# A change to a kernel

A Trainium2 kernel in raw Bass. Each change is traced through the code before it is run; then its result is given, and at the end why.

## The inputs

From the reference program:

~~~python
D_MODEL = 1024
BATCH = 1
SEQ = 256
DEPTH = 2
N_BRANCH = 4
ROPE_THETA = 500000.0
NORM_EPS = 1e-6
NEG_INF = -1e30
QBLOCK = 128
MAX_POS_OFFSET = 1024
A_GROUPS = 4
A_GROUP_DIM = 64
A_WIDTH = A_GROUPS * A_GROUP_DIM
A_CHUNK = 128
B_HEADS = 4
B_HEAD_DIM = 64
B_WIDTH = B_HEADS * B_HEAD_DIM
B_ROT_DIM = B_HEAD_DIM // 4
MOBA_BLOCK = 256
MOBA_TOPK = 3
MOBA_QCHUNK = 64
C_HEADS = 4
C_Q_RANK = 192
C_KV_RANK = 128
C_NOPE_DIM = 64
C_ROPE_DIM = 32
C_V_DIM = 64
C_QK_DIM = C_NOPE_DIM + C_ROPE_DIM
C_WIDTH = C_HEADS * C_V_DIM
D_WIDTH = 256
D_CONV = 31
FFN_DIM = 2816
N_EXPERTS = 8
TOP_K = 2
EXPERT_DIM = 1408
EXPERT_ROWS = 512
N_DENSE = (DEPTH + 1) // 2
N_MOE = DEPTH // 2
GATE_COLS = N_BRANCH * D_MODEL
A_COLS = 2 * A_WIDTH
B_COLS = 3 * B_WIDTH
C_COLS = C_Q_RANK + C_KV_RANK + C_ROPE_DIM
D_COLS = 2 * D_WIDTH
IN_COLS = GATE_COLS + A_COLS + B_COLS + C_COLS + D_COLS
kernel_name = 'hybrid_gated_gmlp_moba_mla_conv_moe_trunk'
~~~

The reference program's inputs, by name, type and shape:

~~~text
x: float32 [1, 256, 1024]
positions: int32 [1, 256]
attn_norm: float32 [2, 1024]
ffn_norm: float32 [2, 1024]
w_in: float32 [2, 1024, 6240]
a_ln_g: float32 [2, 256]
a_ln_b: float32 [2, 256]
a_ws: float32 [2, 4, 128, 128]
a_bs: float32 [2, 4, 128]
b_qn: float32 [2, 64]
b_kn: float32 [2, 64]
c_cq_norm: float32 [2, 192]
c_ckv_norm: float32 [2, 128]
c_w_uq: float32 [2, 192, 384]
c_w_ukv: float32 [2, 128, 512]
c_qn: float32 [2, 96]
c_kn: float32 [2, 96]
d_conv_w: float32 [2, 31, 256]
d_conv_b: float32 [2, 256]
d_ln_g: float32 [2, 256]
d_ln_b: float32 [2, 256]
w_branch: float32 [2, 4, 256, 1024]
w_out: float32 [2, 1024, 1024]
ffn_w_gate: float32 [1, 1024, 2816]
ffn_w_up: float32 [1, 1024, 2816]
ffn_w_down: float32 [1, 2816, 1024]
moe_router: float32 [1, 1024, 8]
moe_router_b: float32 [1, 8]
moe_w_gate: float32 [1, 8, 1024, 1408]
moe_w_up: float32 [1, 8, 1024, 1408]
moe_w_down: float32 [1, 8, 1408, 1024]
~~~

## The kernel

This version passes the check below. Parts that the changes do not touch are left out, as marked.

~~~python
from contextlib import ExitStack
import numpy as np
import concourse.bass as bass
from concourse import mybir
F32 = mybir.dt.float32
F32R = mybir.dt.float32r
I32 = mybir.dt.int32
U32 = mybir.dt.uint32
ALU = mybir.AluOpType
ACT = mybir.ActivationFunctionType
AX_X = mybir.AxisListType.X
P = 128
D = 1024
T = 256
MT = T // P
KD = D // P
DEPTH = 2
NB = 4
BW = 256
HEADS = 4
HD = 64
B_ROT = 16
CQ, CKV, CR = 192, 128, 32
C_QK = HD + CR
D_CONV = 31
FFN = 2816
NE = 8
EDIM = 1408
GATES = NB * D
# ... lines 30 to 33 left out
A_U, A_V = 0, BW
B_Q, B_K, B_V = 2 * BW, 3 * BW, 4 * BW
C_Q = 5 * BW
C_R = C_Q + CQ + CKV
D_A = C_R + CR
D_G = D_A + BW
PIECE = 2048
HALF = PIECE // 2
RING = 3
ERING = 6
CHUNKS = [(D_A, 512), (C_Q, 352), (A_U, 512), (B_Q, 384), (B_Q + 384, 384)]
# ... lines 45 to 54 left out
FFN_BASE = MIX_PIECES
# ... lines 56 to 63 left out
def ffn_piece(kind, i, part=0):
    first = FFN_BASE if i == 0 else FFN_BASE + 4 + 6 * (i - 1)
# ... lines 66 to 75 left out
def piece_half(s):
    if s < GATE0:
        return 2 * CHUNKS[s // 2][1]
    return HALF // 2 if s < W0 and (s - GATE0) % 3 == 2 else HALF
def h_order(k):
    return [(m, g) for g in range(2) for m in range(MT)] if k == 0 else [(m, g) for m in range(MT) for g in range(2)]
# ... lines 82 to 94 left out
def expert_half(j):
    kind, st, part = ORDER[j]
    if kind != "d":
        return 2 * ESTEPS[st]
    return (ESTEPS[st] // P - 2) * D // 2 if part else D
INPUTS = ['x', 'positions', 'attn_norm', 'ffn_norm', 'w_in', 'a_ln_g', 'a_ln_b', 'a_ws', 'a_bs', 'b_qn', 'b_kn',
# ... lines 101 to 107 stand in the diff
        top = [base]
        def place(name, shape, dt=F32):
            n = 4 * int(np.prod(shape[1:]))
            t = nc.alloc_sbuf_tensor_at(name, shape, dt, offset=top[0])
            top[0] += (n + 31) // 32 * 32
            return t
        x = place("x", [P, MT, D])
        h = place("h", [P, MT * D])
        hTh = place("hTh", [P, KD, T], F32R)
        hTl = place("hTl", [P, KD, T], F32R)
# ... lines 118 to 120 left out
        whi = [place(f"whi{i}", [P, HALF], F32R) for i in range(PARTS)]
        wlo = [place(f"wlo{i}", [P, HALF], F32R) for i in range(PARTS)]
        ym = place("ym", [P, MT, D])
        gain = place("gain", [P, D])
        ident = place("ident", [P, P])
        tri384 = place("tri384", [P, 384])
        upper = place("upper", [P, P])
# ... lines 128 to 130 left out
        eps = place("eps", [P, 1])
# ... lines 132 to 143 left out
        posi = place("posi", [P, MT], I32)
# ... lines 145 to 147 left out
        stat = place("stat", [P, 64])
# ... lines 149 to 162 left out
        wsr = place("wsr", [P, 4, P])
        cwr = place("cwr", [P, BW])
        bgain = place("bgain", [P, 2, HD])
        cqkgain = place("cqkgain", [P, 2, C_QK])
        cngain = place("cngain", [P, CQ + CKV])
        again = place("again", [P, 2, BW])
        dcol = place("dcol", [P, 3, 2])
        abs_ = place("abs_", [P, 4])
# ... lines 171 to 224 left out
        ystage = gain
        yrows = nc.dram_tensor("yrows", (PASSES * P, D), F32).ap()
        ypass = yrows.rearrange("(e p) d -> e p d", p=P)
        tokrow = [[t[:, m, :].bitcast(F32) for m in range(MT)] for t in (htokh, htokl)]
        hm = h[:, :].rearrange("p (m d) -> p m d", m=MT)
        scr0, scr1 = h[:, 0:D], h[:, D:2 * D]
# ... lines 231 to 234 left out
        yTl = oTl[:, :, :, :].rearrange("p n k t -> p (n k) t")
        ysq = ym[:, :, :].rearrange("p m d -> p (m d)")
        cn = scr1[:, 0:MT * 320].rearrange("p (m c) -> p m c", m=MT)
        kc = scr1[:, 0:MT * HEADS * C_QK].rearrange("p (m c) -> p m c", m=MT)
# ... lines 239 to 245 stand in the diff
        hi_done, lo_done, w_used = sem("hi_done"), sem("lo_done"), sem("w_used")
        const_ready = sem("const_ready")
        pool_seq, dve_seq, act_seq = sem("pool_seq"), sem("dve_seq"), sem("act_seq")
        gain0_in, gain_in, gain_free = sem("gain0_in"), sem("gain_in"), sem("gain_free")
        param_in = sem("param_in")
        layer_done = sem("layer_done")
        x_new = sem("x_new")
        rms_root, rstd_ready, h_ready = sem("rms_root"), sem("rstd_ready"), sem("h_ready")
        hT_mm, hT_hi, hT_lo = sem("hT_mm"), sem("hT_hi"), sem("hT_lo")
# ... lines 255 to 297 left out
        class Piece:
            def __init__(self, first, i=0, per_round=0, experts=False):
                self.number = first + per_round * i
                self.first = first
                if experts:
                    j = first - MOE_BASE
                    self.slot = j % ERING
                    before = len([q for q in range(MOE_BASE) if (q + OFFSET) % RING == self.slot])
                    self.landed = 16 * (PASS_PIECES // ERING) * i + 16 * (before + j // ERING + 1)
                    self.raw = ering[self.slot]
                    self.depth = ERING
                else:
                    self.slot = (first + OFFSET) % RING
                    self.landed = (16 * (per_round // RING) * i
                                   + 16 * ((first - (self.slot - OFFSET) % RING) // RING + 1))
                    self.raw = ring[self.slot]
# ... lines 314 to 322 stand in the diff
        def split_lo(eng, pc, n=HALF, halves=(0, 1)):
            for hf in halves:
                eng.wait_ge(hi_done, 2 * pc.number + hf + 1)
                q = pc.part(hf)
                nc.vector.tensor_tensor(wlo[q][:, 0:n], pc.raw[:, hf * n:(hf + 1) * n],
                                        whi[q][:, 0:n].bitcast(F32), ALU.subtract).then_inc(lo_done, 1)
        def w_half(eng, pc, hf, n, cols):
            eng.wait_ge(lo_done, 2 * pc.number + hf + 1)
            q = pc.part(hf)
            return (whi[q][:, 0:n].rearrange("p (k c) -> p k c", c=cols),
                    wlo[q][:, 0:n].rearrange("p (k c) -> p k c", c=cols))
        def mm3(o, sh, sl, wh, wl, start, stop):
            nc.tensor.matmul(o, sh, wh, start=start, stop=False)
            nc.tensor.matmul(o, sh, wl, start=False, stop=False)
            return nc.tensor.matmul(o, sl, wh, start=False, stop=stop)
        def mixer_pieces(l):
            b = (MIX_PIECES + FPIECES) * l
            return [Piece(b + i) for i in range(MIX_PIECES)]
        def after_mixer(l, j):
            return Piece(FFN_BASE + j) if l == 0 else Piece(MOE_BASE + j, 0, PASS_PIECES, experts=True)
        n_chunk = len(CHUNKS)
# ... lines 344 to 352 stand in the diff
                dst = pc.raw[:, 0:k * cols].rearrange("p (k c) -> p k c", c=cols)
                sp.dma_start(dst, src).then_inc(raw_in[pc.slot], 16)
            def mixer_stream(l):
                pcs = mixer_pieces(l)
# ... lines 357 to 362 stand in the diff
                    g0 = D * n + 512 * c
                    for part in range(2):
                        fetch(pcs[gate_piece(j) + part], w[:, 4 * part:4 * part + 4, g0:g0 + 512], 4, 512)
                    wb = a['w_branch'][l, n].rearrange("(k p) n -> p k n", p=P)
                    fetch(pcs[branch_piece(j)], wb[:, :, 512 * c:512 * (c + 1)], 2, 512)
                wo = a['w_out'][l].rearrange("(k p) n -> p k n", p=P)
                for j in range(4):
                    fetch(pcs[W0 + j], wo[:, 2 * j:2 * j + 2, :], 2, D)
# ... lines 371 to 374 left out
            for i, n in enumerate(FWIDTHS):
# ... lines 376 to 387 left out
            def expert_stream(p, e):
                sp.wait_ge(lo_done, 2 * MOE_BASE)
                for j, (kind, st, part) in enumerate(ORDER):
                    n = ESTEPS[st]
                    pc = Piece(MOE_BASE + j, p, PASS_PIECES, experts=True)
                    if j == RING:
                        sp.wait_ge(layer_done, 2)
                    if kind == "d":
                        k0 = 512 // P * st + 2 * part
                        nk = n // P - 2 if part else 2
                        src = ed[bass.ds(e, 1), :, k0:k0 + nk, :].rearrange("e p k n -> (e p) k n")
                        fetch(pc, src, nk, D)
                    else:
                        w = eg if kind == "g" else eu
                        src = w[bass.ds(e, 1), :, 4 * part:4 * part + 4, 512 * st:512 * st + n]
                        fetch(pc, src.rearrange("e p k n -> (e p) k n"), 4, n)
            with sp.Fori(0, NE - 1) as p:
                expert_stream(p, p)
            sp.wait_ge(tab_ready, 1)
            last_pass = sp.value_load(lasti[0:1, 0:1], min_val=NE - 1, max_val=PASSES - 1)
            with sp.Fori(NE - 1, last_pass + 1) as p:
                e = sp.value_load(eidi[0:1, bass.ds(p, 1)], min_val=0, max_val=NE - 1)
                expert_stream(p, e)
            for c in range(2):
                for m in range(MT):
                    cols = slice(512 * c, 512 * (c + 1))
                    sp.wait_ge(sca_add, 2 * c + m + 1)
                    sp.dma_start(out[0, P * m:P * (m + 1), cols], x[:, m, cols]).then_inc(out_done, 16)
# ... lines 416 to 448 stand in the diff
            nc.gpsimd.memset(ones[:, :], 1.0)
            nc.gpsimd.memset(fold[:, :], 0.0)
            nc.gpsimd.memset(mean_w[:, :], 1.0 / BW)
            nc.gpsimd.memset(eps[:, :], EPS)
# ... lines 453 to 460 stand in the diff
            nc.gpsimd.affine_select(out=upper[:, :], in_=upper[:, :], compare_op=ALU.is_ge, fill=0.0, base=0,
# ... lines 462 to 468 stand in the diff
            pool.wait_ge(pool_seq, 5)
            nc.gpsimd.affine_select(out=fold[:, :], in_=fold[:, :], compare_op=ALU.not_equal, fill=1.0, base=0,
                                    pattern=[[-1, NE]], channel_multiplier=1).then_inc(pool_seq, 1)
            pool.wait_ge(pool_seq, 6)
            nc.gpsimd.affine_select(out=fold[:, :], in_=fold[:, :], compare_op=ALU.not_equal, fill=1.0, base=-NE,
                                    pattern=[[-1, NE]], channel_multiplier=1)
            nc.gpsimd.affine_select(out=before_e[:, :, :], in_=before_e[:, :, :], compare_op=ALU.is_gt, fill=0.0,
                                    base=0, pattern=[[1, NE], [-1, NE]], channel_multiplier=0).then_inc(iota_ready, 1)
            pool.dma_start(wr[:, :, :], a['moe_router'][0].rearrange("(k p) e -> p k e", p=P)).then_inc(router_in, 16)
            pool.dma_start(rbias[:, :], a['moe_router_b'][0:1, :].to_broadcast([P, NE])).then_inc(router_in, 16)
            pool.wait_ge(raw_in[Piece(9).slot], Piece(9).landed)
# ... lines 480 to 484 left out
            for e in range(NE - 1, PASSES):
                pool.dma_start(ypass[e].rearrange("p (k c) -> p k c", c=P),
                               ones[:, :].unsqueeze(1).to_broadcast([P, D // P, P])).then_inc(fill_in, 16)
# ... lines 488 to 493 left out
                                            bass.IndirectOffsetOnAxis(ap=trowi[:, c, m:m + 1], axis=0)
                                            ).then_inc(tokrow_in[MT * c + m], 16)
        @block.tensor
# ... lines 497 to 503 stand in the diff
                    for j in range(4):
                        last = nc.tensor.transpose(bank[h_bank(k, m, g)][:, P * j:P * (j + 1)],
# ... lines 506 to 512 stand in the diff
                for c in range(2):
                    last = nc.tensor.transpose(bank[6][:, 32 * c:32 * c + D_CONV], cwr[0:D_CONV, P * c:P * (c + 1)],
                                               ident[0:D_CONV, 0:D_CONV])
                last.then_inc(wprep_mm, 1)
            def c_latent_T(l):
                pe.wait_ge(cn_ready, l + 1)
                pe.wait_ge(zpad_ready, l + 1)
                for m in range(MT):
                    o = P * m
                    nc.tensor.transpose(bank[4][:, o:o + P], cn[:, m, 0:P], ident[:, :])
                    nc.tensor.transpose(bank[4][:, 256 + o:256 + o + P], cn[:, m, CQ:CQ + CKV], ident[:, :])
                    last = nc.tensor.transpose(bank[5][0:CQ - P, o:o + P], cn[:, m, P:CQ], ident[:, :])
                last.then_inc(cnT_mm, 1)
# ... lines 526 to 531 stand in the diff
                    nc.tensor.matmul(bank[4 + m][:, 0:384], cT[0:CQ - P, 2, t], uq[0:CQ - P, 1, :], start=False,
                                     stop=True)
                    last = nc.tensor.matmul(bank[6 + m][:, :], cT[:, 1, t], ukv[:, :], start=True, stop=True)
                last.then_inc(up_mm, 1)
            def c_qkT(l):
                pe.wait_ge(cqk_ready, l + 1)
                pe.wait_ge(az_ev, l + 1)
                for w, src in enumerate((ctq, kc)):
                    if w:
                        pe.wait_ge(o_lo[0], l + 1)
                    for hd in range(HEADS):
                        for m in range(MT):
                            b = bank[4 + 2 * w + hd // 2]
                            o = T * (hd % 2) + P * m
                            last = nc.tensor.transpose(b[0:C_QK, o:o + P], src[:, m, C_QK * hd:C_QK * (hd + 1)],
# ... lines 547 to 597 left out
            def d_zT(l):
                pe.wait_ge(hT_lo, 8 * l + 4)
# ... lines 600 to 627 left out
            def by_tokens(pc, hn, n, per_half, out_bank, norm, part):
                w = []
                for m in range(MT):
                    pe.wait_ge(hT_lo, 4 * norm + 2 * m + part + 1)
                    t = slice(P * m, P * (m + 1))
                    for hf in range(2):
# ... lines 634 to 639 left out
                        if m == 1:
                            last.then_inc(w_used, 1)
                    if m == 0 and part == 0:
                        transposed_h(norm, [(1, 1)])
            def tile_by_tile(pc, k, tokens, norm):
                w = [w_half(pe, pc, hf, HALF, D) for hf in range(2)]
                for m in range(MT):
                    for c in range(2):
                        for hf in range(2):
# ... lines 649 to 652 left out
                            if m == 1 and c == 1:
                                last.then_inc(w_used, 1)
# ... lines 655 to 658 left out
            def mixer(l):
                pcs = mixer_pieces(l)
                def columns(s, part, n, b):
                    for hf in range(2):
                        wh, wl = w_half(pe, pcs[s], hf, 2 * n, n)
                        for i in range(2):
                            k = 4 * part + 2 * hf + i
                            for m in range(MT):
                                t = slice(P * m, P * (m + 1))
# ... lines 668 to 673 stand in the diff
                        pe.wait_ge(o_lo[BRANCH_ORDER[i]], l + 1)
                    if j == 0:
                        pe.wait_ge(prj_ev, n_chunk * l + 5)
                    else:
                        pe.wait_ge(br_ev, 2 * STEPS * l + 2 * j)
                    for k in range(2):
                        wh, wl = w_half(pe, pcs[branch_piece(j)], k, 512, 512)
                        for m in range(MT):
                            t = slice(P * m, P * (m + 1))
                            last = mm3(bank[m][:, :], oTh[:, i, k, t], oTl[:, i, k, t], wh[:, 0, :], wl[:, 0, :],
                                       k == 0, k == 1)
                        last.then_inc(w_used, 1)
# ... lines 686 to 694 left out
                def out_piece(j):
# ... lines 696 to 700 left out
                    for hf in range(2):
                        wh, wl = w_half(pe, pcs[W0 + j], hf, HALF, D)
# ... lines 703 to 709 left out
                        last.then_inc(w_used, 1)
# ... lines 711 to 742 left out
                    if s == 31:
                        merged_T(0)
                    if s == 34:
                        merged_T(1)
# ... lines 747 to 753 stand in the diff
                            by_tokens(pcs[part], 2 * n, n, 2, 0, 2, part)
                        else:
                            columns(2 * ci + part, part, n, 2 * (ci % 2))
                        small(2 * ci + part)
# ... lines 758 to 772 left out
            def ffn():
                def gate_up(kind, i, b):
                    n = FWIDTHS[i]
                    kk = HALF // n
                    for part in range(n // 256):
# ... lines 778 to 781 left out
                        for hf in range(2):
                            wh, wl = w_half(pe, pc, hf, HALF, n)
# ... lines 784 to 789 left out
                            last.then_inc(w_used, 1)
# ... lines 791 to 799 left out
                def down(i, part):
                    pe.wait_ge(aT_lo, 2 * i + part + 1)
                    pc = Piece(ffn_piece("d", i, part))
                    for hf in range(2):
                        wh, wl = w_half(pe, pc, hf, HALF, D)
# ... lines 805 to 811 left out
                        last.then_inc(w_used, 1)
# ... lines 813 to 828 left out
            def router():
                idle_products(3)
                pe.wait_ge(wr_lo, 1)
                for k in range(KD):
                    if k % 4 == 0:
                        pe.wait_ge(hT_lo, 14 + k // 2)
# ... lines 835 to 907 left out
            def expert_pass(p, q, side, before=None, more=True):
                first = before is None
                def gate_up_part(pc, st, part, out_bank):
# ... lines 911 to 913 left out
                    for hf in range(2):
                        wh, wl = w_half(pe, pc, hf, 2 * n, n)
# ... lines 916 to 919 left out
                        last.then_inc(w_used, 1)
                def down_part(pc, st, part):
# ... lines 922 to 928 left out
                    for hf in range(2):
                        wh, wl = w_half(pe, pc, hf, HALF // 2 if one else HALF, 512)
# ... lines 931 to 935 left out
                        last.then_inc(w_used, 1)
                def last_down():
# ... lines 938 to 940 left out
                    for c in range(2):
                        for k in range(3):
                            pc = Piece(MOE_BASE + PASS_PIECES - 2 + k // 2, p, PASS_PIECES, experts=True)
                            hf = c if k == 2 else k
                            wh, wl = w_half(pe, pc, hf, HALF // 2 if k == 2 else HALF, 512)
# ... lines 946 to 955 left out
                for j, (kind, st, part) in enumerate(ORDER):
# ... lines 957 to 961 left out
                    if kind == "d":
# ... lines 963 to 968 left out
                        continue
                    if kind == "u" and part == 0 and st == 1:
                        pe.wait_ge(e_act, ES * p + 1)
                    if kind == "g" and part == 0:
# ... lines 973 to 976 left out
                        elif not first:
# ... lines 978 to 980 left out
                        if not more:
                            slot_rows(side)
                        turn(0)
# ... lines 984 to 992 stand in the diff
            ffn()
            transposed_h(2, [(0, 1), (1, 0)])
            mixer(1)
# ... lines 996 to 998 left out
            idle_products(4)
# ... lines 1000 to 1008 left out
        def _(act_e):
            own = [0]
            def link(ins):
                own[0] += 1
                ins.then_inc(act_seq, 1)
                act_e.wait_ge(act_seq, own[0])
            def square_sum(k, m):
                return nc.scalar.activation(ym[:, m, :], x[:, m, :], ACT.Square, accum_out=ssum[:, m:m + 1])
            def norm_upper(k, first, n):
                for m, g in h_order(k)[first:first + n]:
                    act_e.wait_ge(hT_mm, h_count(k, m, g))
                    nc.scalar.copy(hTh[:, 4 * g:4 * g + 4, P * m:P * (m + 1)],
# ... lines 1021 to 1030 stand in the diff
                    square_sum(k, 0)
                    for i in range(4):
                        if i == 3 and k < 3:
                            split_hi(act_e, piece, piece_half(1) if k == 2 else HALF)
                        norm_upper(k, i, 1)
                link(square_sum(k, 1))
                nc.scalar.activation(rstd[:, 0, :], ssum[:, :], ACT.Sqrt, bias=eps[:, 0:1],
                                     scale=1.0 / D).then_inc(rms_root, 1)
            def attention_exp(l, which, m):
                if m == 0:
                    act_e.wait_ge(mx_ready, 2 * l + which + 1)
                for hd in range(HEADS):
                    seg = probs[:, hd, 0:P] if m == 0 else probs[:, hd, P:384]
                    last = nc.scalar.activation(seg, seg, ACT.Exp, bias=stat[:, 4 * m + hd:4 * m + hd + 1],
                                                accum_out=stat[:, 8 + 4 * m + hd:9 + 4 * m + hd])
# ... lines 1046 to 1052 left out
            def o_upper(l, i, b):
                n = BRANCH_ORDER[i]
                act_e.wait_ge(o_mm[n], l + 1)
                nc.scalar.copy(oTh[:, i, :, :], bank[b][:, :].rearrange("p (c t) -> p c t", t=T)).then_inc(o_hi[n], 1)
            def mixer(l):
                pcs = mixer_pieces(l)
                def chunk_ev(ci):
                    c0, n = CHUNKS[ci]
                    act_e.wait_ge(w_used, 2 * pcs[2 * ci + 1].number + 2)
# ... lines 1062 to 1077 left out
                def up_evict():
# ... lines 1079 to 1091 left out
                    nc.scalar.copy(v4[:, 1, :, HD:2 * HD], kv[1][:, :, HD:2 * HD]).then_inc(up_ev, 1)
                def gate_ev(j):
                    act_e.wait_ge(w_used, 2 * pcs[gate_piece(j) + 1].number + 2)
# ... lines 1095 to 1104 left out
                for s in range(MIX_PIECES):
# ... lines 1106 to 1117 left out
                    if s == 4:
                        act_e.wait_ge(cms, l + 1)
                        nc.scalar.activation(stat[:, 16:18], stat[:, 16:18], ACT.Sqrt, bias=eps[:, 0:1], scale=1.0 / CQ)
                        nc.scalar.activation(stat[:, 18:20], stat[:, 18:20], ACT.Sqrt, bias=eps[:, 0:1],
                                             scale=1.0 / CKV).then_inc(cms_root, 1)
                    if s == 5:
                        act_e.wait_ge(cnT_mm, l + 1)
                        nc.scalar.copy(cT[:, 0:2, :], bank[4][:, :].rearrange("p (c t) -> p c t", t=T))
                        nc.scalar.copy(cT[0:CQ - P, 2, :], bank[5][0:CQ - P, 0:T]).then_inc(cnT_ev, 1)
                        chunk_ev(2)
                    if s == 6:
                        act_e.wait_ge(ams, l + 1)
                        nc.scalar.activation(stat[:, 40:44:2], stat[:, 41:45:2], ACT.Sqrt,
                                             bias=eps[:, 0:1]).then_inc(ams_root, 1)
                        up_evict()
                    if s == 7:
                        chunk_ev(3)
                        act_e.wait_ge(qms, l + 1)
                        nc.scalar.activation(stat[:, 20:36], stat[:, 20:36], ACT.Sqrt, bias=eps[:, 0:1],
                                             scale=1.0 / C_QK).then_inc(qms_root, 1)
# ... lines 1138 to 1142 left out
                    if s == 10:
                        act_e.wait_ge(bms, l + 1)
                        nc.scalar.activation(stat[:, 20:36], stat[:, 20:36], ACT.Sqrt, bias=eps[:, 0:1],
                                             scale=1.0 / HD).then_inc(bms_root, 1)
# ... lines 1147 to 1174 left out
                    if s == 26:
                        act_e.wait_ge(dvar_mm, l + 1)
                        nc.scalar.activation(dsd, bank[7][:, 0:T], ACT.Sqrt, bias=eps[:, 0:1]).then_inc(dms_root, 1)
# ... lines 1178 to 1180 left out
                    if s == 28:
                        act_e.wait_ge(do_ready, l + 1)
                        nc.scalar.copy(oTh[:, 3, :, :], dacc[:, :, :]).then_inc(o_hi[3], 1)
# ... lines 1184 to 1191 left out
            def ffn():
                def silu(i, b):
                    act_e.wait_ge(w_used, 2 * Piece(ffn_piece("g", i, FWIDTHS[i] // 256 - 1)).number + 2)
# ... lines 1195 to 1216 left out
            def expert_pass(p, q, side, before=None, more=True):
                first = before is None
                def pc(j):
                    return Piece(MOE_BASE + j, p, PASS_PIECES, experts=True)
                def turned(st):
                    act_e.wait_ge(e_aT_mm, ES * p + st + 1)
                    n = ESTEPS[st]
                    nc.scalar.copy(eaTh[st % 2][:, 0:n], bank[4][:, 0:n]).then_inc(e_aT_hi, 1)
# ... lines 1225 to 1228 left out
                for j, (kind, st, part) in enumerate(ORDER):
                    if j + 2 < PASS_PIECES:
                        split_hi(act_e, pc(j + 2), expert_half(j + 2))
                    if kind == "g" and part == 0 and st == 1 and not more:
                        act_e.wait_ge(y_out, 16 * before + 16)
                        nc.scalar.copy(rowmark[:, :], eps[:, :]).then_inc(rows_landed, 1)
                    if kind == "g" and part:
                        n = ESTEPS[st]
                        act_e.wait_ge(w_used, 2 * pc(j).number + 2)
                        nc.scalar.activation(esig[:, 0:n], bank[2][:, 0:n], ACT.Silu).then_inc(e_sig, 1)
                    if kind == "g" and part == 0 and st == 1:
                        if not more:
                            act_e.wait_ge(pick_mm, 1)
                            nc.scalar.copy(pickT[:, :], bank[7][:, 0:T]).then_inc(pickT_ev, 1)
# ... lines 1243 to 1252 left out
            def rows_out(q):
                act_e.wait_ge(w_used, 2 * (MOE_BASE + PASS_PIECES) + 2 * PASS_PIECES * q)
                for c in range(2):
                    nc.scalar.copy(ystage[:, 512 * c:512 * (c + 1)], bank[c][:, :]).then_inc(y_hi, 1)
# ... lines 1257 to 1259 left out
            def gathered_upper(q, part, b):
                act_e.wait_ge(gat_mm, 4 * q + part + 1)
                nc.scalar.copy(hTh[:, 2 * part:2 * part + 2, :],
                               bank[b][:, :].rearrange("p (k t) -> p k t", t=T)).then_inc(gat_hi, 1)
            def rows_upper():
                act_e.wait_ge(wslot_ready, 1)
                act_e.wait_ge(y_mm, 1)
# ... lines 1267 to 1274 stand in the diff
            nc.scalar.activation(cosT[:, :, :], cosT[:, :, :], ACT.Sin).then_inc(trig_ready, 1)
            mixer(0)
            token_norm(1, after_mixer(0, 1))
            act_e.wait_ge(router_in, 32)
            nc.scalar.copy(wrh, wr[:, :, :]).then_inc(wr_hi, 1)
            ffn()
            token_norm(2, Piece(FFN_BASE + FPIECES + 1))
# ... lines 1282 to 1284 left out
            nc.scalar.copy(lgT[0:2 * NE, :], bank[7][0:2 * NE, 0:T]).then_inc(lgT_ev, 1)
            act_e.wait_ge(rstd_ready, 4)
            for m in range(MT):
                nc.scalar.mul(htokh[:, m, :], hm[:, m, :], rstd[:, 1, m:m + 1]).then_inc(tok_hi, 1)
# ... lines 1289 to 1303 left out
        def _(dve):
            own = [0]
            def link(ins):
                own[0] += 1
                ins.then_inc(dve_seq, 1)
                dve.wait_ge(dve_seq, own[0])
            V = nc.vector
            def lower_hT(k, groups):
                for m, g in groups:
                    dve.wait_ge(hT_hi, h_count(k, m, g))
                    o = slice(P * m, P * (m + 1))
# ... lines 1315 to 1327 stand in the diff
                        for c in range(2):
                            if m == 0 or c == 0:
                                dve.wait_ge(tile_done, 3 * stage - 2 + 2 * m + c)
                            else:
                                dve.wait_ge(w_used, 2 * last_piece.number + 2)
                            cols = slice(512 * c, 512 * (c + 1))
                            o = x[:, m, cols]
                            V.tensor_tensor(o, o, bank[sum_bank(k, m, c)][:, :], ALU.add).then_inc(x_new, 1)
                            dve.wait_ge(x_new, 4 * (k - 1) + 2 * m + c + 1)
                            V.tensor_tensor(hm[:, m, cols], o, gain[:, cols], ALU.mult).then_inc(h_ready, 1)
                            if k < 3 and m == 1 and c == 0:
# ... lines 1339 to 1346 stand in the diff
                    lower_hT(k, [(0, 0), (1, 0), (0, 1), (1, 1)])
                else:
                    lower_hT(k, [(0, 1), (1, 0)])
                    split_lo(dve, piece, piece_half(1) if k == 2 else HALF)
                    lower_hT(k, [(1, 1)])
# ... lines 1352 to 1386 left out
            def prep(l):
                dve.wait_ge(wprep_mm, l + 1)
                V.tensor_tensor(wsT[:, :, :], bank[7][:, :].rearrange("p (g t) -> p g t", t=P),
                                upper[:, :].unsqueeze(1).to_broadcast([P, 4, P]), ALU.mult)
                V.memset(zpad[:, :, 0:D_CONV - 1], 0.0)
                V.tensor_copy(cw[:, :, :], bank[6][:, 0:64].rearrange("p (c j) -> p c j", c=2)[:, :, 0:D_CONV]
                              ).then_inc(wprep_ev, 1)
            def c_norm_latents(l):
                dve.wait_ge(c_sq, l + 1)
                lat = prj[:, :, C_Q:C_Q + 320]
                sq = scr0[:, 0:640].rearrange("p (m c) -> p m c", m=MT)
                V.tensor_reduce(stat[:, 16:18], sq[:, :, 0:CQ], AX_X, ALU.add)
# ... lines 1399 to 1405 stand in the diff
                    last = V.scalar_tensor_tensor(out=cn[:, m, CQ:320], in0=lat[:, m, CQ:320],
                                                  scalar=stat[:, 18 + m:19 + m], in1=cngain[:, CQ:320],
                                                  op0=ALU.mult, op1=ALU.mult)
                last.then_inc(cn_ready, 1)
            def c_sum_qk(l):
                dve.wait_ge(up_ev, l + 1)
                for w in range(2):
                    sq = ysq[:, 768 * w:768 * (w + 1)].rearrange("p (m h c) -> p m h c", m=MT, h=HEADS)
                    dst = stat[:, 20 + 8 * w:28 + 8 * w].rearrange("p (m h) -> p m h", m=MT)
                    last = V.tensor_reduce(dst, sq, AX_X, ALU.add)
# ... lines 1416 to 1425 left out
            def c_rotate_qk(l):
# ... lines 1427 to 1430 left out
                for w, src in enumerate((ctq[:, :, :], kc)):
                    src = src.rearrange("p m (h c) -> p (m h) c", h=HEADS)
# ... lines 1433 to 1443 left out
            def b_rotate_qk(l):
                qk = prj[:, :, B_Q:B_Q + 512]
# ... lines 1446 to 1450 left out
                for m in range(MT):
                    src = qk[:, m, :].rearrange("p (w h c) -> p w h c", w=2, h=HEADS)
# ... lines 1453 to 1457 left out
            def softmax_start(l, which):
# ... lines 1459 to 1466 left out
                V.tensor_reduce(stat[:, 4:8], probs[:, :, P:384], AX_X, ALU.max, negate=True).then_inc(mx_ready, 1)
# ... lines 1468 to 1480 left out
            def a_norm(l):
                dve.wait_ge(prj_ev, n_chunk * l + 3)
                for m in range(MT):
                    V.bn_stats(stat[:, 46 + 6 * m:52 + 6 * m], prj[:, m, A_V:A_V + BW])
                link(V.engine_nop())
                for m in range(MT):
                    last = V.bn_aggr(stat[:, 40 + 2 * m:42 + 2 * m], stat[:, 46 + 6 * m:52 + 6 * m])
                link(last)
# ... lines 1489 to 1494 stand in the diff
                link(last)
                v = prj[:, :, A_V:A_V + BW]
                link(V.tensor_tensor(v, v, again[:, 0, :].unsqueeze(1).to_broadcast([P, MT, BW]), ALU.mult))
                V.tensor_tensor(v, v, again[:, 1, :].unsqueeze(1).to_broadcast([P, MT, BW]),
                                ALU.add).then_inc(vln_ready, 1)
            def a_gate(l):
                dve.wait_ge(az_mm, l + 1)
                z = bank[4][:, :].rearrange("p (m c) -> p m c", m=MT)
                for g in range(4):
                    u = prj[:, :, A_U + HD * g:A_U + HD * (g + 1)]
                    last = V.scalar_tensor_tensor(out=u, in0=z[:, :, HD * g:HD * (g + 1)], scalar=abs_[:, g:g + 1],
# ... lines 1506 to 1546 left out
            def merge(l, j, pc):
                i, c = j // 2, j % 2
                dve.wait_ge(gate_sig, 2 * STEPS * l + 2 * j + 2)
                dve.wait_ge(w_used, 2 * pc.number + 2)
# ... lines 1551 to 1569 left out
            def mixer(l):
                pcs = mixer_pieces(l)
# ... lines 1572 to 1633 left out
            def ffn():
                def gated(i, b):
                    n = FWIDTHS[i]
                    for m in range(MT):
                        dve.wait_ge(sig_ready, 2 * i + m + 1)
                        if m == 0:
                            dve.wait_ge(w_used, 2 * Piece(ffn_piece("u", i, n // 256 - 1)).number + 2)
# ... lines 1641 to 1768 left out
            def expert_pass(p, q, side, before=None, more=True):
                first = before is None
# ... lines 1771 to 1777 left out
                def product(j, st):
                    n = ESTEPS[st]
                    dve.wait_ge(w_used, 2 * pc(j).number + 2)
# ... lines 1781 to 1840 left out
            def gathered_lower(q, part, b):
                dve.wait_ge(gat_hi, 4 * q + part + 1)
                V.tensor_tensor(hTl[:, 2 * part:2 * part + 2, :], bank[b][:, :].rearrange("p (k t) -> p k t", t=T),
                                hTh[:, 2 * part:2 * part + 2, :].bitcast(F32), ALU.subtract).then_inc(gat_lo, 1)
# ... lines 1845 to 1853 left out
            dve.wait_ge(const_ready, 1)
            dve.wait_ge(pos_in, 16)
# ... lines 1856 to 1897 left out
~~~

## The check

Each version is built for the chip and then run in the instruction-level simulator with its race detector on. The run must end, and the outputs must be finite and agree with the reference within bounds. A version can fail by a data race, a semaphore race, a deadlock, NaN or inf, wrong values, a read of memory that it has not written, or a refusal by the build. The simulator fills memory that was never written with NaN and refuses most reads of bytes that still belong to an earlier tile.

## Change 1, to the kernel above

~~~diff
--- before.py
+++ after.py
@@ -101,7 +101,8 @@
           'c_cq_norm', 'c_ckv_norm', 'c_w_uq', 'c_w_ukv', 'c_qn', 'c_kn', 'd_conv_w', 'd_conv_b', 'd_ln_g',
           'd_ln_b', 'w_branch', 'w_out', 'ffn_w_gate', 'ffn_w_up', 'ffn_w_down', 'moe_router', 'moe_router_b',
           'moe_w_gate', 'moe_w_up', 'moe_w_down']
-N_PARAM = 17
+N_EARLY = 5
+N_PARAM = 12
 def build_trunk(nc, a, out):
     with ExitStack() as ctx:
         base = (nc.sbuf_base + 63) // 64 * 64
@@ -239,7 +240,9 @@
         bank = [ctx.enter_context(nc.psum_tensor(f"bank{i}", [P, 512], F32)) for i in range(8)]
         def sem(name):
             return ctx.enter_context(nc.semaphore(name))
-        x_in = [sem(f"x_in{m}") for m in range(MT)]
+        x_in = [[sem(f"x_in{m}{g}") for g in range(2)] for m in range(MT)]
+        first_in, ident_ready, early_in = sem("first_in"), sem("ident_ready"), sem("early_in")
+        gain0_clear = sem("gain0_clear")
         pos_in, iota_ready = sem("pos_in"), sem("iota_ready")
         out_done = sem("out_done")
         raw_in = [sem(f"raw_in{i}") for i in range(ERING)]
@@ -314,9 +317,12 @@
                     self.depth = RING
             def part(self, hf):
                 return (2 * self.first + hf) % PARTS
-        def split_hi(eng, pc, n=HALF):
-            eng.wait_ge(raw_in[pc.slot], pc.landed)
-            for hf in range(2):
+        def split_hi(eng, pc, n=HALF, halves=(0, 1)):
+            if pc.first == 0 and halves[0] == 0:
+                eng.wait_ge(first_in, 16)
+            else:
+                eng.wait_ge(raw_in[pc.slot], pc.landed)
+            for hf in halves:
                 if pc.first >= PARTS // 2:
                     eng.wait_ge(w_used, 2 * pc.number + hf + 1 - PARTS)
                 nc.scalar.copy(whi[pc.part(hf)][:, 0:n], pc.raw[:, hf * n:(hf + 1) * n]).then_inc(hi_done, 1)
@@ -344,9 +350,16 @@
         block = ctx.enter_context(nc.Block())
         @block.sync
         def _(sp):
-            sp.dma_start(x[:, 0, :], a['x'][0, 0:P, :]).then_inc(x_in[0], 16)
-            sp.dma_start(gain[:, :], a['attn_norm'][0:1, :].to_broadcast([P, D])).then_inc(gain0_in, 16)
-            sp.dma_start(x[:, 1, :], a['x'][0, P:2 * P, :]).then_inc(x_in[1], 16)
+            def first_half(hf):
+                dst = Piece(0).raw[:, hf * HALF:(hf + 1) * HALF].rearrange("p (k c) -> p k c", c=512)
+                w = a['w_in'][0].rearrange("(k p) n -> p k n", p=P)
+                c0 = GATES + CHUNKS[0][0]
+                return sp.dma_start(dst, w[:, 2 * hf:2 * hf + 2, c0:c0 + 512])
+            sp.dma_start(x[:, 0, 0:512], a['x'][0, 0:P, 0:512]).then_inc(x_in[0][0], 16)
+            first_half(0).then_inc(first_in, 16)
+            first_half(1).then_inc(raw_in[Piece(0).slot], 16)
+            for m in range(MT):
+                sp.dma_start(x[:, m, 512:D], a['x'][0, P * m:P * (m + 1), 512:D]).then_inc(x_in[m][1], 16)
             def fetch(pc, src, k, cols):
                 if pc.first >= pc.depth:
                     sp.wait_ge(lo_done, 2 * pc.number - 2 * pc.depth + 2)
@@ -357,6 +370,8 @@
                 w = a['w_in'][l].rearrange("(k p) n -> p k n", p=P)
                 for ci, (c0, n) in enumerate(CHUNKS):
                     for part in range(2):
+                        if l == 0 and ci == 0 and part == 0:
+                            continue
                         fetch(pcs[2 * ci + part], w[:, 4 * part:4 * part + 4, GATES + c0:GATES + c0 + n], 4, n)
                 for j in range(STEPS):
                     n, c = BRANCH_ORDER[j // 2], j % 2
@@ -416,33 +431,40 @@
             sp.wait_ge(out_done, 64)
         @block.gpsimd
         def _(pool):
-            pool.dma_start(posi[:, :], a['positions'][0].rearrange("(m p) -> p m", p=P),
-                           allow_slow_non_contiguous=True).then_inc(pos_in, 16)
             def load_gain(k):
                 pool.wait_ge(gain_free, 2 * k)
                 src = a['attn_norm' if k % 2 == 0 else 'ffn_norm'][k // 2:k // 2 + 1, :]
                 pool.dma_start(gain[:, :], src.to_broadcast([P, D])).then_inc(gain_in, 16)
-            def row(dst, src, slow=False):
-                pool.dma_start(dst, src, allow_slow_non_contiguous=slow).then_inc(param_in, 16)
+            def early(dst, src, slow=False):
+                pool.dma_start(dst, src, allow_slow_non_contiguous=slow).then_inc(early_in, 16)
+            def row(dst, src):
+                pool.dma_start(dst, src, allow_slow_non_contiguous=True).then_inc(param_in, 16)
             def load_params(l):
                 def vec(name):
                     return a[name][l:l + 1, :]
-                for i, w in enumerate('qk'):
-                    row(bgain[:, i, :], vec(f'b_{w}n').to_broadcast([P, HD]))
-                    row(cqkgain[:, i, :], vec(f'c_{w}n').to_broadcast([P, C_QK]))
-                row(cngain[:, 0:CQ], vec('c_cq_norm').to_broadcast([P, CQ]))
-                row(cngain[:, CQ:CQ + CKV], vec('c_ckv_norm').to_broadcast([P, CKV]))
-                row(again[:, 0, :], vec('a_ln_g').to_broadcast([P, BW]))
-                row(again[:, 1, :], vec('a_ln_b').to_broadcast([P, BW]))
-                row(wsr[:, :, :], a['a_ws'][l].rearrange("g t s -> t g s"))
-                row(abs_[:, :], a['a_bs'][l].rearrange("g t -> t g"), slow=True)
+                early(cwr[0:D_CONV, :], a['d_conv_w'][l])
+                early(wsr[:, :, :], a['a_ws'][l].rearrange("g t s -> t g s"))
+                early(dcol[:, 0, :], a['d_conv_b'][l].rearrange("(c p) -> p c", p=P), slow=True)
+                early(cngain[:, 0:CQ], vec('c_cq_norm').to_broadcast([P, CQ]))
+                early(cngain[:, CQ:CQ + CKV], vec('c_ckv_norm').to_broadcast([P, CKV]))
                 row(uq[:, 0, :], a['c_w_uq'][l, 0:P, :])
                 row(uq[0:CQ - P, 1, :], a['c_w_uq'][l, P:CQ, :])
                 row(ukv[:, :], a['c_w_ukv'][l])
-                row(cwr[0:D_CONV, :], a['d_conv_w'][l])
-                for i, name in enumerate(('d_conv_b', 'd_ln_g', 'd_ln_b')):
-                    row(dcol[:, i, :], a[name][l].rearrange("(c p) -> p c", p=P), slow=True)
+                row(again[:, 0, :], vec('a_ln_g').to_broadcast([P, BW]))
+                row(again[:, 1, :], vec('a_ln_b').to_broadcast([P, BW]))
+                row(abs_[:, :], a['a_bs'][l].rearrange("g t -> t g"))
+                for i, w in enumerate('qk'):
+                    row(cqkgain[:, i, :], vec(f'c_{w}n').to_broadcast([P, C_QK]))
+                for i, w in enumerate('qk'):
+                    row(bgain[:, i, :], vec(f'b_{w}n').to_broadcast([P, HD]))
+                for i, name in enumerate(('d_ln_g', 'd_ln_b')):
+                    row(dcol[:, 1 + i, :], a[name][l].rearrange("(c p) -> p c", p=P))
             nc.gpsimd.memset(ident[:, :], 0.0).then_inc(pool_seq, 1)
+            pool.wait_ge(pool_seq, 1)
+            nc.gpsimd.affine_select(out=ident[:, :], in_=ident[:, :], compare_op=ALU.not_equal, fill=1.0, base=0,
+                                    pattern=[[-1, P]], channel_multiplier=1).then_inc(ident_ready, 1)
+            pool.dma_start(posi[:, :], a['positions'][0].rearrange("(m p) -> p m", p=P),
+                           allow_slow_non_contiguous=True).then_inc(pos_in, 16)
             nc.gpsimd.memset(tri384[:, :], 0.0).then_inc(pool_seq, 1)
             nc.gpsimd.memset(upper[:, :], 1.0).then_inc(pool_seq, 1)
             nc.gpsimd.memset(upstrict[:, :], 1.0).then_inc(pool_seq, 1)
@@ -453,8 +475,6 @@
             for i in range(16):
                 nc.gpsimd.memset(inv[:, i:i + 1], float(np.float32(THETA) ** np.float32(-2.0 * i / 32)))
             pool.wait_ge(pool_seq, 4)
-            nc.gpsimd.affine_select(out=ident[:, :], in_=ident[:, :], compare_op=ALU.not_equal, fill=1.0, base=0,
-                                    pattern=[[-1, P]], channel_multiplier=1)
             for c in (0, 256):
                 nc.gpsimd.affine_select(out=tri384[:, c:c + P], in_=tri384[:, c:c + P], compare_op=ALU.is_ge,
                                         fill=NEG, base=0, pattern=[[-1, P]], channel_multiplier=1)
@@ -462,7 +482,7 @@
                                     pattern=[[1, P]], channel_multiplier=-1)
             nc.gpsimd.affine_select(out=upstrict[:, :], in_=upstrict[:, :], compare_op=ALU.is_gt, fill=0.0, base=0,
                                     pattern=[[1, P]], channel_multiplier=-1).then_inc(const_ready, 1)
-            pool.wait_ge(raw_in[Piece(0).slot], Piece(0).landed)
+            pool.wait_ge(raw_in[Piece(1).slot], Piece(1).landed)
             load_params(0)
             nc.gpsimd.iota(iotai[:, :], pattern=[[1, P]], base=0, channel_multiplier=0)
             nc.gpsimd.memset(before_e[:, :, :], 1.0).then_inc(pool_seq, 1)
@@ -497,7 +517,7 @@
         def _(pe):
             def idle_products(n):
                 for _ in range(n):
-                    nc.tensor.matmul(bank[3][:, 0:P], ident[:, :], upper[:, :], start=True, stop=True)
+                    nc.tensor.matmul(bank[3][:, 0:P], ident[:, :], ident[:, :], start=True, stop=True)
             def transposed_h(k, groups=None):
                 for m, g in groups or h_order(k):
                     pe.wait_ge(h_ready, h_count(k, m, g))
@@ -506,7 +526,7 @@
                                                    hm[:, m, P * (4 * g + j):P * (4 * g + j + 1)], ident[:, :])
                     last.then_inc(hT_mm, 1)
             def prep(l):
-                pe.wait_ge(param_in, 16 * N_PARAM * (l + 1))
+                pe.wait_ge(early_in, 16 * N_EARLY * (l + 1))
                 pe.wait_ge(hT_lo, 8 * l + 4)
                 for g in range(4):
                     nc.tensor.transpose(bank[7][:, P * g:P * (g + 1)], wsr[:, g, :], ident[:, :])
@@ -526,6 +546,7 @@
             def c_up(l):
                 pe.wait_ge(cnT_ev, l + 1)
                 pe.wait_ge(wprep_ev, l + 1)
+                pe.wait_ge(param_in, 16 * N_PARAM * (l + 1))
                 for m in range(MT):
                     t = slice(P * m, P * (m + 1))
                     nc.tensor.matmul(bank[4 + m][:, 0:384], cT[:, 0, t], uq[:, 0, :], start=True, stop=False)
@@ -668,6 +689,20 @@
                                 last = mm3(bank[b + m][:, 0:n], hTh[:, k, t], hTl[:, k, t], wh[:, i, :], wl[:, i, :],
                                            k == 0, k == KD - 1)
                         last.then_inc(w_used, 1)
+                def first_columns():
+                    for hf in range(2):
+                        wh, wl = w_half(pe, pcs[0], hf, 1024, 512)
+                        for i in range(2):
+                            k = 2 * hf + i
+                            for m in range(MT):
+                                if k == 0:
+                                    pe.wait_ge(hT_lo, m + 1)
+                                t = slice(P * m, P * (m + 1))
+                                last = mm3(bank[m][:, :], hTh[:, k, t], hTl[:, k, t], wh[:, i, :], wl[:, i, :],
+                                           k == 0, False)
+                        last.then_inc(w_used, 1)
+                        if hf == 0:
+                            transposed_h(0, [(0, 1), (1, 1)])
                 def branch(j):
                     i = j // 2
                     if j % 2 == 0:
@@ -747,7 +782,10 @@
                 for ci, (c0, n) in enumerate(CHUNKS):
                     for part in range(2):
                         if ci == 0 and l == 0:
-                            pe.wait_ge(hT_lo, 2 * part + 2)
+                            if part == 0:
+                                first_columns()
+                                continue
+                            pe.wait_ge(hT_lo, 4)
                         if ci >= 2 and part == 0:
                             pe.wait_ge(prj_ev, n_chunk * l + ci - 1)
                         if ci == 0 and l == 1:
@@ -984,9 +1022,9 @@
                     if kind == "u" and part and st == ES - 1 and side and more:
                         for half in range(2):
                             gather(q + 1, half, 5 + half)
-            pe.wait_ge(const_ready, 1)
-            idle_products(4)
-            transposed_h(0)
+            pe.wait_ge(ident_ready, 1)
+            idle_products(5)
+            transposed_h(0, [(0, 0), (1, 0)])
             idle_products(6)
             mixer(0)
             transposed_h(1, [(0, 1), (1, 0)])
@@ -1021,10 +1059,13 @@
                                    bank[h_bank(k, m, g)][:, :].rearrange("p (k t) -> p k t", t=P)).then_inc(hT_hi, 1)
             def token_norm(k, piece=None):
                 if k == 0:
-                    norm_upper(k, 0, 2)
-                    split_hi(act_e, Piece(0), piece_half(0))
+                    norm_upper(k, 0, 1)
+                    split_hi(act_e, Piece(0), piece_half(0), (0,))
+                    norm_upper(k, 1, 1)
+                    split_hi(act_e, Piece(0), piece_half(0), (1,))
                     norm_upper(k, 2, 2)
                     split_hi(act_e, Piece(1), piece_half(1))
+                    act_e.wait_ge(const_ready, 1)
                     link(square_sum(k, 0))
                 else:
                     act_e.wait_ge(x_new, 4 * (k - 1) + 2)
@@ -1267,8 +1308,11 @@
                 nc.scalar.mul(yh[:, 0:512], bank[0][:, :], wslot[:, 0:1]).then_inc(y_hi, 1)
                 act_e.wait_ge(y_mm, 2)
                 nc.scalar.mul(yfull[:, :], bank[1][:, :], wslot[:, 0:1]).then_inc(y_hi, 1)
-            act_e.wait_ge(const_ready, 1)
-            nc.scalar.copy(stat[:, 63:64], eps[:, :])
+            act_e.wait_ge(gain0_clear, 1)
+            act_e.dma_start(gain[0:P:32, :], a['attn_norm'][0:1, :].to_broadcast([4, D])).then_inc(gain0_in, 16)
+            act_e.dma_start(x[:, 1, 0:512], a['x'][0, P:2 * P, 0:512]).then_inc(x_in[1][0], 16)
+            act_e.wait_ge(ident_ready, 1)
+            nc.scalar.copy(stat[:, 63:64], ident[:, 0:1])
             token_norm(0)
             act_e.wait_ge(ang_ready, 2)
             nc.scalar.activation(sinT[:, :, :], sinT[:, :, :], ACT.Sin)
@@ -1315,13 +1359,23 @@
                     V.tensor_tensor(hTl[:, 4 * g:4 * g + 4, o],
                                     bank[h_bank(k, m, g)][:, :].rearrange("p (k t) -> p k t", t=P),
                                     hTh[:, 4 * g:4 * g + 4, o].bitcast(F32), ALU.subtract).then_inc(hT_lo, 1)
+            def scaled(c):
+                for m in range(MT):
+                    dve.wait_ge(x_in[m][c], 16)
+                    cols = slice(512 * c, 512 * (c + 1))
+                    V.tensor_tensor(hm[:, m, cols], x[:, m, cols], gain[:, cols], ALU.mult).then_inc(h_ready, 1)
             def token_norm(k, last_piece=None, stage=0, piece=None):
                 if k == 0:
+                    V.memset(gain[:, :], 0.0).then_inc(gain0_clear, 1)
                     dve.wait_ge(gain0_in, 16)
-                    for m, c in h_order(0):
-                        dve.wait_ge(x_in[m], 16)
-                        cols = slice(512 * c, 512 * (c + 1))
-                        V.tensor_tensor(hm[:, m, cols], x[:, m, cols], gain[:, cols], ALU.mult).then_inc(h_ready, 1)
+                    V.stream_shuffle(gain[:, 0:512], gain[:, 0:512], [0] * 32)
+                    link(V.stream_shuffle(gain[:, 512:D], gain[:, 512:D], [0] * 32))
+                    scaled(0)
+                    lower_hT(k, [(0, 0)])
+                    split_lo(dve, Piece(0), piece_half(0), (0,))
+                    lower_hT(k, [(1, 0)])
+                    split_lo(dve, Piece(0), piece_half(0), (1,))
+                    scaled(1)
                 else:
                     dve.wait_ge(gain_in, 16 * k)
                     for m in range(MT):
@@ -1339,8 +1393,6 @@
                                 lower_hT(k, [(0, 0)])
                 V.engine_nop().then_inc(gain_free, 2)
                 if k == 0:
-                    lower_hT(k, [(0, 0), (1, 0)])
-                    split_lo(dve, Piece(0), piece_half(0))
                     lower_hT(k, [(0, 1), (1, 1)])
                     split_lo(dve, Piece(1), piece_half(1))
                 elif k == 3:
@@ -1399,7 +1451,7 @@
                 V.tensor_reduce(stat[:, 18:20], sq[:, :, CQ:320], AX_X, ALU.add).then_inc(cms, 1)
                 dve.wait_ge(cms_root, l + 1)
                 link(V.reciprocal(stat[:, 16:20], stat[:, 16:20]))
-                dve.wait_ge(param_in, 16 * N_PARAM * (l + 1))
+                dve.wait_ge(early_in, 16 * N_EARLY * (l + 1))
                 for m in range(MT):
                     V.scalar_tensor_tensor(out=cn[:, m, 0:CQ], in0=lat[:, m, 0:CQ], scalar=stat[:, 16 + m:17 + m],
                                            in1=cngain[:, 0:CQ], op0=ALU.mult, op1=ALU.mult)
@@ -1489,6 +1541,7 @@
                 V.tensor_copy(stat[:, 36:38], stat[:, 40:44:2]).then_inc(ams, 1)
                 dve.wait_ge(ams_root, l + 1)
                 link(V.reciprocal(stat[:, 38:40], stat[:, 40:44:2]))
+                dve.wait_ge(param_in, 16 * N_PARAM * (l + 1))
                 for m in range(MT):
                     v = prj[:, m, A_V:A_V + BW]
                     last = V.tensor_scalar(v, v, stat[:, 36 + m:37 + m], stat[:, 38 + m:39 + m], ALU.subtract, ALU.mult)
~~~

### Trace

1. The diff in order.
- `N_PARAM` 17 becomes `N_EARLY = 5` and `N_PARAM = 12`.
- `x_in` becomes [m][g]; `first_in`, `ident_ready`, `early_in` and `gain0_clear` are new.
- `split_hi` takes `halves` and a `first_in` wait for piece 0.
- SP loads x in column halves and piece 0 in two halves, and `fetch` of piece 0 is skipped.
- Pool: ident is built first, posi moves after it, parameters are split over two semaphores, and the load gate becomes piece 1.
- PE: `idle_products` uses ident twice, `prep` waits `early_in`, `c_up` waits `param_in`, `first_columns` is new, and the start waits `ident_ready`.
- ACT: piece 0 is split by halves, the `const_ready` wait moves, and ACT issues the gain and x DMAs.
- DVE: gain memset, shuffles, `scaled`, `lower_hT` interleaved with `split_lo`, and new parameter waits.

2. Do the counts match? Early: cwr, wsr, dcol 0 and two cngain parts make 5, so 80. Row: uq twice, ukv, again twice, abs_, cqkgain twice, bgain twice and dcol twice make 12, so 192. Both are waited only at full totals, so mixed completions inside one semaphore do no harm. Counts agree.

3. Piece 0 on SP. `first_half(hf)` writes raw columns 1024·hf to 1024·hf+1023 as [2, 512] from k rows 2hf and 2hf+1. This is the layout `fetch` gave with k = 4. Half 0 raises `first_in`; half 1 raises `raw_in[slot]` to 16, which is `Piece(0).landed`. `split_hi(..., (0,))` waits `first_in` 16 and reads half 0; `(1,)` takes the else branch and waits `raw_in`. Later counts for that slot see one increment of 16 as before. The refill still waits `lo_done`, which follows both halves through `hi_done`. Each DMA has its own semaphore, which meets the Trainium skill's DMA warning on two transfers sharing one count.

4. Gain. DVE: `V.memset(gain[:, :], 0.0).then_inc(gain0_clear, 1)`. ACT waits 1, then DMAs `gain[0:P:32, :]`, partitions 0, 32, 64, 96. DVE waits `gain0_in` 16, then shuffles with mask `[0] * 32`. Does this fill all rows with the vector? The skill's Vector pages call the shuffle a 32-way permute, with free routing between quadrants only for at most 32 active partitions; over 128 partitions each quadrant therefore takes its own partition 0, which is why four rows are loaded. The memset writes the other 124 rows, so the in-place read meets no unwritten bytes. Every DMA partition step is in dim 0. The operand is SBUF fp32, with input and output starting at partition 0. Does `scaled(0)` read gain before the first shuffle lands? `link` waits the completion of the second shuffle, which the in-order DVE queue finishes after the first. Ordered.

5. x and hm. `scaled(0)` waits `x_in[0][0]` and `x_in[1][0]` and raises `h_ready` to 1, 2; `scaled(1)` waits the [m][1] pair and raises it to 3, 4. `h_order(0)` is (0,0), (1,0), (0,1), (1,1), so the counts name the same tiles. ACT reads all of x in `square_sum` after `norm_upper(k, 2, 2)`, so after `hT_mm` 4, `h_ready` 4 and all four x loads. The gain release nop stands after `scaled(1)`, so Pool's next gain load cannot overtake those reads.

6. Run the start by hand for a cycle.
- PE: `ident_ready`, 5 idle products, transposes for `h_ready` 1, 2, then 6 idle products.
- ACT: copy (0,0), half 0 high, copy (1,0), half 1 high, then waits `hT_mm` 3.
- DVE: lower (0,0) needs `hT_hi` 1, low half 0 needs `hi_done` 1, lower (1,0) needs 2, low half 1 needs 2, then `scaled(1)`.
- PE `first_columns`, hf 0: `lo_done` 1, `hT_lo` 1 for m = 0 and 2 for m = 1; products k = 0, 1; `w_used` 1; transposes waiting `h_ready` 3, 4; then hf 1 with `lo_done` 2, `w_used` 2.
- ACT then gets `hT_mm` 3, 4 and DVE lowers to `hT_lo` 4, which PE awaits before part 1.
ACT's opening wait on `gain0_clear` needs DVE to reach its memset; DVE lines 1845 to 1853 are left out, but nothing printed makes that memset depend on ACT. No cycle appears.

7. Accumulation. k = 0 has `start=True` on banks 0 and 1, and the others run to k = 3 with `stop=False`. Part 1 goes on with k = 4 to 7 and stops at 7. Do the (0,1) and (1,1) transposes inside hf 0 disturb those banks? `h_bank` is left out; however the old code wrote banks 0 and 1 after only `hT_lo` 2, with the g = 1 tiles still to be read, so those tiles must sit elsewhere. For g = 0, bank 0 is now written after `hT_lo` 1 and bank 1 after 2; this matters only if tile (1,0) were in bank 0, which the printed lines do not tell.

8. `continue` also skips `small(0)` for layer 0. What did it do? The body is partly left out. Every printed part of `small` is at s = 31 and 34. `prep` needs `hT_lo` 4, so calling it at s = 0 would have stalled the old PE behind g = 1 and all parameters. No printed line shows work at s = 0, so this stays open.

9. Parameter readers. PE `prep` waits all 80 early bytes' counts before wsr and cwr. DVE waits `early_in` before cngain. uq and ukv: `c_up` waits 192. cqkgain: after `up_ev`, which follows `up_mm` and so the `c_up` wait. again and abs_: `a_norm` waits 192 itself, and `a_gate` follows. bgain and dcol 1, 2 are for later DVE or ACT steps, after `up_ev` or `up_mm`. dcol 0 is in the early five, and the D convolution needs cw from `wprep_mm`. Each chain closes.

10. Constants. PE reads only ident before waiting on others. `pool_seq`: ident memset 1, wait 1, then tri384, upper, upstrict reach 4; before_e reaches 5 and fold 6, agreeing with the printed waits. The eps bias is read by Sqrt after `act_e.wait_ge(const_ready, 1)`. The early ACT copy now reads `ident[:, 0:1]` after `ident_ready`. DVE has its own `const_ready` wait for upper. mean_w on PE comes at about s = 26, after `wprep_ev`, hence after DVE. Pool's gate on piece 1 cannot hang, because `pc.first >= pc.depth` is false for it.

11. Weighing. The riskiest new access is the shuffle of gain after a four-row DMA; `dve.wait_ge(gain0_in, 16)`, the memset and `link` close it. The remaining doubts are the skipped `small(0)`, whose loss would show as a hang on a missing count, and the unseen `h_bank`. No printed line gives a fault, so the forecast is a pass.

Verdict before the run: it passes the check (chance of passing: 80 in 100).

### Result

The version passed the check. It also gave the right result on a Trainium2 chip.

## Why change 1 passed

A near version read memory that it had not written, or went out of bounds:

~~~text
RuntimeError: Attempt to read data for sbuf tensor gain_71 (id: 28) accessed memory that's partially uninitialized
~~~

From that version to this one:

~~~diff
--- before.py
+++ after.py
@@ -243,4 +243,5 @@
         x_in = [[sem(f"x_in{m}{g}") for g in range(2)] for m in range(MT)]
         first_in, ident_ready, early_in = sem("first_in"), sem("ident_ready"), sem("early_in")
+        gain0_clear = sem("gain0_clear")
         pos_in, iota_ready = sem("pos_in"), sem("iota_ready")
         out_done = sem("out_done")
@@ -1308,4 +1309,5 @@
                 act_e.wait_ge(y_mm, 2)
                 nc.scalar.mul(yfull[:, :], bank[1][:, :], wslot[:, 0:1]).then_inc(y_hi, 1)
+            act_e.wait_ge(gain0_clear, 1)
             act_e.dma_start(gain[0:P:32, :], a['attn_norm'][0:1, :].to_broadcast([4, D])).then_inc(gain0_in, 16)
             act_e.dma_start(x[:, 1, 0:512], a['x'][0, P:2 * P, 0:512]).then_inc(x_in[1][0], 16)
@@ -1365,4 +1367,5 @@
             def token_norm(k, last_piece=None, stage=0, piece=None):
                 if k == 0:
+                    V.memset(gain[:, :], 0.0).then_inc(gain0_clear, 1)
                     dve.wait_ge(gain0_in, 16)
                     V.stream_shuffle(gain[:, 0:512], gain[:, 0:512], [0] * 32)
~~~

The place most easily broken is `gain`. The change replaces a broadcast DMA to all 128 partitions with `act_e.dma_start(gain[0:P:32, :], ...)`, which writes 4 of them. `V.stream_shuffle(gain[:, 0:512], gain[:, 0:512], [0] * 32)` then takes all 128 partitions as input, though mask 0 selects only the first row of each 32.

The line that keeps this legal is `V.memset(gain[:, :], 0.0).then_inc(gain0_clear, 1)`: it writes the other 124 rows. `act_e.wait_ge(gain0_clear, 1)` puts the DMA after the memset, so zeros cannot overwrite the loaded rows, and `dve.wait_ge(gain0_in, 16)` puts the shuffles after the DMA. `link` on the second shuffle holds the first multiply.

The near version lacks exactly the semaphore, the wait and the memset, and its message names `gain_71` as "partially uninitialized". It does not name the instruction; the first shuffle is the likely reader, being the first printed read of `gain` after the DMA. The message and the repair together point to the deciding rule: the checker counts a shuffle's whole input as read. Whether the near version would compute right values on a chip is not run; since the mask discards the 124 rows, harm there is unlikely.

The trace in hindsight. The forecast was right. Step 4 decided it: "The memset writes the other 124 rows, so the in-place read meets no unwritten bytes", with the semaphore chain quoted beside it.

Step 4 credits the Vector pages of the skill with the limit of 32 active partitions on free quadrant routing; it is the GPSIMD page that states it, and the Vector page gives only the 32-way permute.

Step 9's "all 80 early bytes' counts" is false: 80 is the semaphore total, 5 DMAs of 16, as step 2 says.

Step 9's `cqkgain`, `bgain` and `dcol` readers and step 10's `mean_w` reader rest on left-out lines. Step 7 rests on the unseen `h_bank`, and step 8 on the unseen body of `small`. The pass settles both doubts for the simulator: the skipped `small(0)` starved no wait, and writing bank 0 after `hT_lo` 1 met no conflict. The chip run gave the right result too.

To carry over. When a full broadcast load is replaced by a few rows plus a shuffle over all partitions, check that every row of the shuffle's input is written first, and that the fill is ordered before the load.
